# A change to a kernel

A Trainium2 kernel in raw Bass. Each change is traced through the code before it is run; then its result is given, and at the end why.

## The inputs

From the reference program:

~~~python
D_MODEL = 1024
BATCH = 1
SEQ = 256
DEPTH = 2
SSD_EXPAND = 2
SSD_INNER = SSD_EXPAND * D_MODEL
SSD_HEAD_DIM = 64
SSD_HEADS = SSD_INNER // SSD_HEAD_DIM
SSD_GROUPS = 4
SSD_STATE = 128
SSD_CONV = 5
SSD_CHUNK = 128
SSD_CONV_CH = SSD_INNER + 2 * SSD_GROUPS * SSD_STATE
DIFF_HEAD_DIM = 64
DIFF_HEADS = D_MODEL // (2 * DIFF_HEAD_DIM)
DIFF_WIDTH = DIFF_HEADS * 2 * DIFF_HEAD_DIM
Q_BLOCK = 128
ROPE_THETA = 10000.0
MEM_TOKENS = 256
CROSS_HEADS = 4
CROSS_HEAD_DIM = D_MODEL // CROSS_HEADS
CROSS_WIDTH = CROSS_HEADS * CROSS_HEAD_DIM
N_BRANCH = 3
IN_COLS = (SSD_INNER + SSD_CONV_CH + 2 * SSD_HEADS + 4 * DIFF_WIDTH
           + 2 * CROSS_WIDTH + N_BRANCH * D_MODEL)
DEEPNORM_ALPHA = (2 * DEPTH) ** 0.25
DEEPNORM_BETA = (8 * DEPTH) ** -0.25
NORM_EPS = 1e-5
N_META = 16
CONV_GROUPS = 8
CONV_GROUP_DIM = 64
D_CONV = CONV_GROUPS * CONV_GROUP_DIM
CONV_WIDTH = 3
MLA_HEADS = 8
QK_NOPE = 64
QK_ROPE = 32
V_HEAD = 64
Q_LORA = 256
KV_LORA = 128
NEG_INF = -1e30
def setup_inputs(seed=0):
    out = dict(first_inputs(seed))
    for name, value in second_inputs(seed + 1).items():
        if name != "x":
            out[name + "_2"] = value
    return out
def setup_inputs(seed=0):
    import zlib
    import numpy as np
    out = dict(_drawn_inputs(seed))
    spreads = {}
    factors = {'mem': 6.403,
     'conv_b': 8.0,
     'd_skip': 8.0,
     'ssd_norm_w': 8.0,
     'diff_lam': 8.0,
     'diff_norm_w': 8.0,
     'w_mem_kv': 6.037,
     'w_br_cross': 6.103,
     'gate_b': 8.0,
     'ln_g': 3.697,
     'ln_b': 3.611,
     'mix_b_gate_2': 8.0,
     'q_norm_g_2': 8.0,
     'kv_norm_g_2': 8.0}
    for name, (base, spread) in spreads.items():
        noise = np.random.default_rng([zlib.crc32(name.encode()), seed]).standard_normal(out[name].shape)
        drawn = base * np.exp(spread * noise) if base else spread * noise
        out[name] = __import__('jax').numpy.asarray(drawn.astype(out[name].dtype))
    for name, factor in factors.items():
        out[name] = (out[name] * factor).astype(out[name].dtype)
    return out
~~~

## The kernel

This version passes the check below. Parts that the changes do not touch are left out, as marked.

~~~python
import math
from contextlib import ExitStack
import concourse.bass as bass
from concourse import mybir
import numpy as np
F32 = mybir.dt.float32
F32R = mybir.dt.float32r
I32 = mybir.dt.int32
ACT = mybir.ActivationFunctionType
ALU = mybir.AluOpType
AXX = mybir.AxisListType.X
ds = bass.ds
P = 128
D = 1024
KT = D // P
DEPTH = 2
SEQ = 256
META = 16
TOK2 = META + SEQ
TOK_TILES = [(0, 128), (128, 128), (256, 16)]
SSD_INNER, SSD_HEADS, GROUPS, HEADS_PER_GROUP = 2048, 32, 4, 8
# ... lines 22 to 33 left out
SUB = 4
# ... lines 35 to 37 left out
D_FF = 2816
FT = D_FF // P
# ... lines 40 to 45 left out
PB_CONVB, PB_NORM, PB_GATE, PB_LNG, PB_LNB, PB_DNW = 0, 24, 40, 64, 72, 80
PB_ROWS = 81
PA_ROWS = CONV_TAPS * CONV_TILES
PC_LNG, PC_LNB, PC_GATE, PC_CONV, PC_QN, PC_KVN = 0, 24, 48, 64, 76, 78
PC_ROWS = 79
K_ID = 0
K_MU = K_ID + P
K_ML = K_MU + 2 * P
K_ONES = K_ML + 2 * P
K_MEAN = K_ONES + P
# ... lines 56 to 62 left out
K_EPS = K_INV + 1
K_SUB = K_EPS + 2
K_COLS = K_SUB + P
PARAM_LOADS = 1 + DEPTH * 18
RAW = 2
# ... lines 68 to 73 stand in the diff
A_H, B_H, C_H, D_H = 0, 32, 64, 76
BASE2_Q, BASE2_H = DEPTH * L1_Q, SETUP_H + DEPTH * L1_H
L2_Q, L2_H = 46, 92
DN_Q = 11
M1_Q, M3_Q, M4_Q, M5_Q, F2_Q = 17, 21, 25, 27, 29
M1_H, M3_H, M4_H, M5_H, F2_H = 26, 34, 54, 62, 66
# ... lines 80 to 121 left out
def build(nc, a):
    ctx = ExitStack()
    with ctx:
        def sb(name, shape, dt=F32):
            return ctx.enter_context(nc.sbuf_tensor(name, shape, dt))
# ... lines 127 to 132 left out
        w_hi = sb("w_hi", [P, PARTS, KT, P], F32R)
        w_lo = sb("w_lo", [P, PARTS, KT, P], F32R)
        const = sb("const", [P, K_COLS])
        xT = sb("xT", [P, KT, TOK2])
        x_hi = sb("x_hi", [P, KT, TOK2], F32R)
        x_lo = sb("x_lo", [P, KT, TOK2], F32R)
        mem_hi = sb("mem_hi", [P, KT, SEQ], F32R)
# ... lines 140 to 144 left out
        scratch, scratch_r = overlaid("scratch", [P, SCRATCH])
        pa_all = sb("pa_all", [P, DEPTH, PA_ROWS])
# ... lines 147 to 152 stand in the diff
        skip = sb("skip", [P, DEPTH, 16])
        cosT = sb("cosT", [P, SEQ])
        sinT = sb("sinT", [P, SEQ])
# ... lines 156 to 160 left out
        norm_bias = sb("norm_bias", [P, KT])
        stats = sb("stats", [P, 64])
        ps = [ctx.enter_context(nc.psum_tensor(f"ps{i}", [P, 512], F32)) for i in range(8)]
        def view(buf, at, n, w):
            return buf[:, at:at + n * w].rearrange("p (n w) -> p n w", w=w)
        ident = const[:, K_ID:K_ID + P]
# ... lines 167 to 178 left out
        lat_sq = view(big, 1024 + 8 * TOK2, 3, TOK2)
        y_conv = view(big, FT * TOK2, 4, TOK2)
# ... lines 181 to 186 stand in the diff
            def __call__(self, n, w):
                v = view(scratch, self.at, n, w)
# ... lines 189 to 191 left out
        cut = Cut()
# ... lines 193 to 197 left out
        cut = Cut()
        conv_in = cut(6, SEQ + 4)
# ... lines 200 to 211 left out
        cut = Cut()
# ... lines 213 to 221 left out
        cut = Cut(8192)
        part = cut(6, SEQ)
        m_sum = cut(2, SEQ)
        cut = Cut()
# ... lines 226 to 231 stand in the diff
        b_in, c_in, cu = cut(4, TOK2), cut(4, TOK2), cut(4, TOK2 + 4)
        lat_raw, lat, lat_rs = cut(3, TOK2), cut(3, TOK2), cut(3, TOK2)
# ... lines 234 to 238 left out
        out_tok = view(big, 0, 2, D)
# ... lines 240 to 242 left out
        wr = [sem(f"weights_in{i}") for i in range(RAW)]
        hi_ready = sem("weights_hi_ready")
        lo_ready = sem("weights_lo_ready")
        gd = sem("tile_done")
# ... lines 247 to 262 stand in the diff
            return w.rearrange("l (k p) c -> l p k c", p=P)
# ... lines 264 to 269 left out
        def _(sp):
# ... lines 271 to 332 left out
            def feed_forward(l, Q, up, down):
                with sp.Fori(0, FT // 2) as i:
                    for u in range(2):
                        cols(Q + i, u, l, up, u * D_FF + i * 256)
                with sp.Fori(0, 2) as i:
                    for u in range(6):
                        cols(Q + i * 3 + DN_Q, u, l, down, (u // 3) * 256 + i * 512, (u % 3) * 8, DOWN_KT[u % 3])
            with sp.Fori(0, DEPTH) as l:
# ... lines 341 to 346 left out
                with sp.Fori(0, 4) as i:
# ... lines 348 to 352 left out
                    sp.dma_start(w_ukv, wcols("w_ukv_2", l, 0, 1, i * 256, 256)).then_inc(S["mla_weights"], 16)
# ... lines 354 to 356 left out
                        unit(L + i + M4_Q, u, l, (0, 4, 0, 2 * P, "w_br_conv_2", 0, c), (4, 4, 0, 2 * P, "w_br_mla_2", 0, c))
# ... lines 358 to 377 stand in the diff
            with pool.Fori(0, DEPTH) as l:
                pool.memset(y_sum, 0.0)
                with pool.Fori(0, 4 * GROUPS // 2) as p:
                    for t in range(2):
                        pool.drain()
# ... lines 383 to 389 stand in the diff
            mm = pe.matmul
            def bank(T, k):
                pe.wait_ge(gf[k % 2], T + k // 2 + 1)
# ... lines 393 to 398 left out
            def read(T, k):
                pe.wait_ge(gf[k % 2], T + k // 2 + 2)
            def split(Q, p):
                pe.wait_ge(lo_ready, 4 * Q + p + 1 + LO_CREDIT)
            def passes(out, s, j, x, xj, first, last):
                wh, wl, xh, xl = w_hi[:, s, j, :], w_lo[:, s, j, :], x[0][:, xj, :], x[1][:, xj, :]
                mm(out, wh, xh, start=first, stop=False)
                mm(out, wh, xl, start=False, stop=False)
                return mm(out, wl, xh, start=False, stop=last)
            def proj(Q, T, k, p, x, n=SEQ, j0=0, nk=KT):
                bank(T, k)
                split(Q, p)
                for j in range(j0, j0 + nk):
                    m = passes(ps[k % 2][:, 0:n], p % PARTS, j, x, j, j == j0, j == j0 + nk - 1)
                return m.then_inc(gd, 1)
            x1 = (x_hi[:, :, META:TOK2], x_lo[:, :, META:TOK2])
# ... lines 415 to 435 stand in the diff
            def turn(srcs):
                nonlocal k
                pe.wait_ge(gf[k % 2], k // 2 + 1)
# ... lines 439 to 457 left out
            tri_le, tri_ge = mu[:, 0:P], ml[:, P:2 * P]
# ... lines 459 to 469 stand in the diff
                    for d, t, parts in ((0, 0, ((tri_le, 0),)), (0, 1, ((ones, 0), (tri_le, 1))),
                                        (1, 1, ((tri_ge, 1),)), (1, 0, ((ones, 1), (tri_ge, 0)))):
                        c = slice(d * SSD_HEADS, (d + 1) * SSD_HEADS)
# ... lines 473 to 478 left out
                    mm(rows_out[:, P:SEQ], a_tok[:, 1, fwd], tri_le, start=False, stop=True)
                    mm(rows_out[:, SEQ:2 * SEQ], a_tok[:, 1, bwd], ml, start=True, stop=False)
                    mm(rows_out[:, SEQ:SEQ + P], a_tok[:, 0, bwd], tri_ge, start=False, stop=True).then_inc(S["row_done"], 1)
# ... lines 482 to 492 stand in the diff
                        pe.wait_ge(S["cum_ready"], l + 1)
                        pe.wait_ge(S["row_ready"], l + 1)
# ... lines 495 to 635 left out
                def project_out(Q, T, NL, x, n, merged):
                    pe.wait_ge(S["merged_ready"], merged + 3)
                    for o in range(2):
                        bank(T, o)
                        split(Q, o)
                        for j in range(KT - 2):
                            passes(ps[o][:, 0:n], o, j, x, j, j == 0, False)
                    pe.wait_ge(S["merged_ready"], merged + 4)
                    for o in range(2):
# ... lines 645 to 680 stand in the diff
                for n in range(4):
                    for u in range(3):
                        for o in range(2):
                            if u == 0:
                                bank(T + FT, 2 * n + o)
                            p = 6 * n + 2 * u + o
                            split(Q + DN_Q, p)
                            if n == o == 0:
                                pe.wait_ge(S["h_ready"], f * FT + 8 * u + DOWN_KT[u])
                            for j in range(DOWN_KT[u]):
# ... lines 691 to 716 stand in the diff
                mm(ps[2][:, 0:TOK2], ones, lat_sq[:, 1, :], start=False, stop=True)
                mm(ps[3][:, 0:TOK2], ones, lat_sq[:, 2, :], start=True, stop=True).then_inc(S["lsum_done"], 1)
                read(T, 3)
# ... lines 720 to 776 left out
                with pe.Fori(0, 2) as i:
                    pe.wait_ge(S["mla_ready"], l * 4 + 5)
                    Q, T = L + i + M4_Q, LH + i * 4 + M4_H
                    for p in range(4):
                        proj(Q, T, 2 * p, p, y2, TOK2, 0, 4)
# ... lines 782 to 795 stand in the diff
                return act.activation(out, in_, f, **kw)
            def copy(out, in_, scale=1.0):
                return act.activation(out, in_, ACT.Copy, scale=scale)
            def done(T, k):
                act.wait_ge(gd, T * 2 + k + 1)
            def split(Q, p):
                if p % 2 == 0:
                    act.wait_ge(wr[p // 2 % RAW], (Q + p // PARTS + 1) * UNIT_INC)
                copy(w_hi[:, p % PARTS, :, :], raw[:, p // 2 % RAW, :, (p % 2) * P:(p % 2 + 1) * P]).then_inc(hi_ready, 1)
# ... lines 805 to 810 stand in the diff
                for h in range(2):
                    act.wait_ge(S["centred"], NL * 2 + h + 1)
                    t = slice(2 * h, 2 * h + 2)
                    fn(squares[:, t, 0:n], xT[:, t, c], ACT.Square).then_inc(S["sq_ready"], 1)
# ... lines 815 to 828 stand in the diff
            taps, pb_, pc_ = [t[:, :, :].rearrange("p l n -> p (l n)") for t in (pa_all, pb_all, pc_all)]
# ... lines 830 to 837 left out
            for f in range(KT):
                done(0, k)
                copy(mem_hi[:, f, :], ps[k % 2][:, 0:SEQ]).then_inc(S["mem_hi_ready"], 1)
                k += 1
# ... lines 842 to 847 stand in the diff
            m.then_inc(S["sel_ready"], 1)
            act.wait_ge(S["lam_dot"], 1)
            fn(stats[:, 4:8], stats[:, 0:4], ACT.Exp).then_inc(S["lam_exp"], 1)
# ... lines 851 to 864 left out
            with act.Fori(0, DEPTH) as l:
                L, LH = l * L1_Q, l * L1_H + SETUP_H
                for g in range(GROUPS):
                    Q, T, G = L + g * 4 + A_Q, LH + g * 8 + A_H, l * GROUPS + g
                    def conv_tanh(j):
# ... lines 870 to 872 left out
                        fn(xbc_t[:, j % 2, :], xbc[:, j, :], ACT.Tanh).then_inc(S["conv_tanh"], 1)
                    zeros = view(const, K_CAUS2, 6, 2)
                    copy(conv_in[:, :, 0:2], zeros)
# ... lines 876 to 882 stand in the diff
                           bias=pb_[:, ds(l * PB_ROWS + first + PB_CONVB, 1)]).then_inc(S["first_tap"], 1)
# ... lines 884 to 943 left out
                    def evac(k, out, scale=1.0):
                        done(T, k)
                        copy(out, ps[k % 2][:, 0:SEQ], scale).then_inc(gf[k % 2], 1)
# ... lines 947 to 999 left out
                for c in range(8):
# ... lines 1001 to 1003 left out
                    copy(y_hi[:, 4 * c:4 * c + 4, :], y_all[:, 4 * c:4 * c + 4, :]).then_inc(S["y_hi_ready"], 1)
                with act.Fori(0, 4) as i:
                    Q, T = L + i * 2 + C_Q, LH + i * 3 + C_H
                    for p, k in ((4, 0), (5, 1), (6, 0), (7, 1), (8, 2), (9, 3), (10, 4), (11, 5)):
# ... lines 1008 to 1022 stand in the diff
                        fn(ff_t[:, j, :], ps[j][:, 0:TOK2], ACT.Tanh, scale=0.5).then_inc(S["ff_tanh"], 1)
                        split(Q + i, j + 4)
                    for j in range(2):
# ... lines 1026 to 1032 stand in the diff
                        square(T + FT, 4, TOK2)
                        square(T + FT, 5, TOK2)
                    n, u, o = r // 6, r % 6 // 2, r % 2
                    if u < 2:
# ... lines 1037 to 1053 stand in the diff
                evac(T, 3, kr_raw[0:QD, :], m=QD)
                split(Q, 7)
# ... lines 1056 to 1103 left out
                with act.Fori(0, 2) as i:
                    Q, T = L + i + M4_Q, LH + i * 4 + M4_H
                    for j in range(2):
                        for p in (2 * j, 2 * j + 1):
# ... lines 1108 to 1126 stand in the diff
            taps, pb_, pc_ = [t[:, :, :].rearrange("p l n -> p (l n)") for t in (pa_all, pb_all, pc_all)]
            def done(T, k):
                v.wait_ge(gd, T * 2 + k + 1)
            def read(T, k):
                v.wait_ge(gf[k % 2], T + k // 2 + 2)
            hh_f, conv_f, mla_f = h_hi.bitcast(F32), y2_hi[:, 0:4, :].bitcast(F32), y2_hi[:, 4:8, :].bitcast(F32)
            xh_f, wh_f = x_hi[:, :, :].bitcast(F32), w_hi[:, :, :, :].bitcast(F32)
            def flat(x):
                return x.rearrange("p a s -> p (a s)")
            def wide(x, n):
                return x.unsqueeze(1).to_broadcast([P, n, x.shape[1]])
# ... lines 1138 to 1140 left out
            def split(Q, p):
                v.wait_ge(hi_ready, 4 * Q + p + 1)
                tt(w_lo[:, p % PARTS, :, :], raw[:, p // 2 % RAW, :, (p % 2) * P:(p % 2 + 1) * P], wh_f[:, p % PARTS, :, :],
                   ALU.subtract).then_inc(lo_ready, 1)
# ... lines 1145 to 1147 left out
            for f in range(KT):
                v.wait_ge(S["mem_hi_ready"], f + 1)
                tt(mem_lo[:, f, :], ps[f % 2][:, 0:SEQ], mem_hi[:, f, :].bitcast(F32), ALU.subtract).then_inc(gf[f % 2], 1)
            for h in range(2):
                v.wait_ge(S["x_hi_ready"], 4 * h + 4)
                x_rest(h)
# ... lines 1154 to 1159 stand in the diff
            v.tensor_reduce(stats[:, 0:2 * DEPTH], lam_tmp.rearrange("p l (a c) -> p (l a) c", a=4)[:, 0:2 * DEPTH, :], AXX,
                            ALU.add).then_inc(S["lam_dot"], 1)
            v.wait_ge(S["lam_exp"], 1)
# ... lines 1163 to 1192 left out
            def sum_tile(T, NL, o, scale, n):
                if o == 0:
                    v.wait_ge(S["x_full"], NL + 1)
                done(T, o)
                c, p = slice(TOK2 - n, TOK2), ps[o % 2][:, 0:n]
                if o < SUB:
# ... lines 1199 to 1239 stand in the diff
            with v.Fori(0, DEPTH) as l:
# ... lines 1241 to 1425 left out
                with v.Fori(0, 4) as i:
# ... lines 1427 to 1440 left out
                    v.wait_ge(S["merged_hi"], l * 4 + i + 1)
                    tt(x_lo[:, ds(i * 2, 2), META:TOK2], m_sum, xh_f[:, ds(i * 2, 2), META:TOK2], ALU.subtract).then_inc(S["merged_ready"], 1)
                for o in range(KT):
# ... lines 1444 to 1475 stand in the diff
                for k in range(5):
# ... lines 1477 to 1575 left out
                for o in range(KT):
# ... lines 1577 to 1585 stand in the diff
        "w_uq_2", "kv_norm_g_2", "w_ukv_2", "w_br_conv_2", "w_br_mla_2", "w_o_2", "ffn2_w_up_2", "ffn2_w_down_2",
        "ln_g_2", "ln_b_2"]
# ... lines 1588 to 1594 stand in the diff
        arrays[f"in_{name}"] = v
# ... lines 1596 to 1602 left out
~~~

## The check

Each version is built for the chip and then run in the instruction-level simulator with its race detector on. The run must end, and the outputs must be finite and agree with the reference within bounds. A version can fail by a data race, a semaphore race, a deadlock, NaN or inf, wrong values, a read of memory that it has not written, or a refusal by the build. The simulator fills memory that was never written with NaN and refuses most reads of bytes that still belong to an earlier tile.

## Change 1, to the kernel above

~~~diff
--- before.py
+++ after.py
@@ -68,6 +68,7 @@
 PARTS = 4
 UNIT_INC = 32
 LO_CREDIT = 3
+WARM = 30
 SETUP_H = 15
 L1_Q, L1_H = 42, 80
 A_Q, B_Q, C_Q, D_Q = 0, 16, 32, 40
@@ -147,6 +148,8 @@
         pb_all = sb("pb_all", [P, DEPTH, PB_ROWS])
         pc_all = sb("pc_all", [P, DEPTH, PC_ROWS])
         w_dt = sb("w_dt", [P, DEPTH, KT, 2 * SSD_HEADS])
+        w_dt_hi = sb("w_dt_hi", [P, DEPTH, KT, 2 * SSD_HEADS], F32R)
+        w_dt_lo = sb("w_dt_lo", [P, DEPTH, KT, 2 * SSD_HEADS], F32R)
         dt_bias = sb("dt_bias_b", [P, DEPTH, 64])
         neg_a = sb("neg_a", [P, DEPTH, 64])
         skip_all = sb("skip_all", [P, DEPTH, SSD_HEADS])
@@ -181,6 +184,7 @@
         y2_lo = view(big_r, FT * TOK2, 8, TOK2)
         gate1 = view(gates, 0, 24, SEQ)
         gate2 = view(gates, 0, 16, TOK2)
+        out_bank = (ps[0], ps[1], ps[5], ps[6])
         class Cut:
             def __init__(self, at=0):
                 self.at = at
@@ -226,6 +230,7 @@
         part2, m_sum2 = cut(4, TOK2), cut(2, TOK2)
         cut = Cut()
         squares = cut(KT, TOK2)
+        x_sum, off_sum, sq_sum = cut(2, TOK2), cut(1, TOK2)[:, 0, :], cut(2, TOK2)
         off2, rstd, rstd_in = cut(1, TOK2)[:, 0, :], cut(1, TOK2)[:, 0, :], cut(1, TOK2)[:, 0, :]
         ff_t, ff_g, ff_h = cut(2, TOK2), cut(2, TOK2), cut(2, TOK2)
         cut = Cut()
@@ -247,16 +252,16 @@
         gf = [sem(f"bank_free{i}") for i in range(2)]
         out_done = sem("out_done")
         params_in = sem("params_in")
-        names = ("x_hi_ready mem_hi_ready rope_ready x_ready dt_done dt_pre dt_exp a_ready row_done row_hi row_ready cum_ready sel_ready first_tap conv_acc "
+        names = ("dt_hi_ready dt_lo_ready x_hi_ready mem_hi_ready rope_ready x_ready dt_done dt_pre dt_exp a_ready row_done row_hi row_ready cum_ready sel_ready first_tap conv_acc "
                  "conv_tanh conv_ready xs_turned xdt_ready cb_done bc_done expo_ready decay_ready w_ready y_done "
                  "y_gated y_squared sq_added ssq_done ssd_var ssd_rs ssd_ready "
                  "rot_done qk_ready s_done s_max p_ready mix_ready mix_turned mixT_ready pv_done o_squared osum_done "
                  "o_var o_rsq att_ready dg_tanh cg_tanh cs_done cs_max cp_ready cn_ready "
                  "cturned cT_ready cpv_done cross_ready "
-                 "y_hi_ready y_split merged_sum merged_hi merged_ready mean_done centred sq_ready off_done off_squared var_done var_ready rstd_ready ln_scaled bias_ready x_full "
+                 "y_hi_ready y_split merged_sum merged_hi merged_ready mean_done centred x_summed off_summed sq_summed sq_ready off_done off_squared var_done var_ready rstd_ready ln_scaled bias_ready x_full "
                  "ff_tanh h_hi_ready h_ready down_part mla_weights conv2_made mla_hi lat_squared lsum_done lvar_ready lrs_ready lat_ready "
                  "krot_done kr_ready qrot_done q_ready s2_done s2_masked s2_max "
-                 "lam_dot lam_exp nega_exp angles_ready p2_ready p2_norm p2_turned p2T_ready pv2_done mla_ready out_ready")
+                 "lam_dot lam_exp nega_exp angles_ready p2_ready p2_norm p2_turned p2T_ready pv2_done mla_ready x_out out_turned out_copied_act out_copied_dve")
         S = {n: sem(n) for n in names.split()}
         block = ctx.enter_context(nc.Block())
         def rows(w):
@@ -358,20 +363,21 @@
                 for u in range(4):
                     cols(L + M5_Q, u, l, "w_o_2", u * 256)
                 feed_forward(l, L + F2_Q, "ffn2_w_up_2", "ffn2_w_down_2")
-            for slot in range(RAW):
-                sp.wait_ge(lo_ready, 4 * (BASE2_Q + DEPTH * L2_Q) + 2 * slot + 1)
-                sp.sem_inc(wr[slot], UNIT_INC)
-            for t in range(2):
-                for b in range(2):
-                    sp.wait_ge(gf[b], BASE2_H + DEPTH * L2_H + t + 2)
-                sp.dma_start(a["out"][0, t * P:(t + 1) * P, :], out_tok[:, t, :]).then_inc(out_done, 16)
-            sp.wait_ge(out_done, 32)
+            sp.wait_ge(S["out_copied_act"], 1)
+            sp.dma_start(a["out"][0, 0:P, 0:512], out_tok[:, 0, 0:512]).then_inc(out_done, 16)
+            sp.wait_ge(S["out_copied_dve"], 1)
+            sp.dma_start(a["out"][0, P:2 * P, 0:512], out_tok[:, 1, 0:512]).then_inc(out_done, 16)
+            sp.wait_ge(S["out_copied_act"], 2)
+            sp.dma_start(a["out"][0, 0:P, 512:D], out_tok[:, 0, 512:D]).then_inc(out_done, 16)
+            sp.wait_ge(S["out_copied_dve"], 2)
+            sp.dma_start(a["out"][0, P:2 * P, 512:D], out_tok[:, 1, 512:D]).then_inc(out_done, 16)
+            sp.wait_ge(out_done, 64)
         @block.gpsimd
         def _(pool):
             def add_bias(NL, n):
                 pool.wait_ge(S["bias_ready"], NL + 1)
+                pool.wait_ge(S["x_ready"], NL * KT + KT + KT)
                 for o in range(KT):
-                    pool.wait_ge(S["x_ready"], NL * KT + KT + o + 1)
                     x = xT[:, o, TOK2 - n:TOK2]
                     m = pool.tensor_tensor(x, x, norm_bias[:, o:o + 1].to_broadcast([P, n]), ALU.add)
                 m.then_inc(S["x_full"], 1)
@@ -383,7 +389,7 @@
                         pool.wait_ge(S["y_squared"], l * 16 + p * 2 + t + 1)
                         pool.tensor_tensor(y_sum, y_sum, y_sq[:, t, :], ALU.add).then_inc(S["sq_added"], 1)
                 add_bias(l, SEQ)
-            with pool.Fori(0, 3 * DEPTH) as n:
+            with pool.Fori(0, 3 * DEPTH - 1) as n:
                 add_bias(n + DEPTH, TOK2)
         @block.tensor
         def _(pe):
@@ -415,21 +421,51 @@
             x2 = (x_hi, x_lo)
             mem = (mem_hi, mem_lo)
             y1, y2, hidden = (y_hi, y_lo), (y2_hi, y2_lo), (h_hi, h_lo)
-            def mean_part(T, o, n):
+            def first_three(Q, T, x, ready, n):
+                for o in range(2):
+                    bank(T, o)
+                for o in range(3):
+                    split(Q, o)
+                outs = (ps[0][:, 0:n], ps[1][:, 0:n], ps[6][:, 0:n])
+                for j in range(KT):
+                    pe.wait_ge(S["x_hi_ready"], ready + j + 1)
+                    for o, out in enumerate(outs):
+                        mm(out, w_hi[:, o, j, :], x[0][:, j, :], start=(j == 0), stop=False)
+                    for o, out in enumerate(outs):
+                        mm(out, w_lo[:, o, j, :], x[0][:, j, :], start=False, stop=False)
+                    pe.wait_ge(S["x_ready"], ready + j + 1)
+                    for o, out in enumerate(outs):
+                        m = mm(out, w_hi[:, o, j, :], x[1][:, j, :], start=False, stop=(j == KT - 1))
+                        if j == KT - 1:
+                            m.then_inc(gd, 1)
+            def mean_tiles(NL, n):
+                pe.wait_ge(S["x_summed"], NL + 1)
+                mm(ps[2][:, 0:n], const[:, K_SUB:K_SUB + P], x_sum[:, 0, 0:n], start=True, stop=True).then_inc(S["mean_done"], 1)
+            def off_first(NL, n):
+                pe.wait_ge(S["off_summed"], NL + 1)
+                mm(ps[4][:, 0:n], const[:, K_MEAN:K_MEAN + P], off_sum[:, 0:n], start=True, stop=False)
+            def square_first(NL, n):
+                pe.wait_ge(S["sq_summed"], NL + 1)
+                mm(ps[3][:, 0:n], const[:, K_MEAN:K_MEAN + P], sq_sum[:, 0, 0:n], start=True, stop=False)
+            def off_part(T, o, n):
                 read(T, o)
-                m = mm(ps[2][:, 0:n], const[:, K_SUB:K_SUB + P], xT[:, o, TOK2 - n:TOK2], start=(o == 0), stop=(o == SUB - 1))
-                if o == SUB - 1:
-                    m.then_inc(S["mean_done"], 1)
+                m = mm(ps[4][:, 0:n], const[:, K_MEAN:K_MEAN + P], xT[:, o, TOK2 - n:TOK2], start=False, stop=(o == KT - 1))
+                if o == KT - 1:
+                    m.then_inc(S["off_done"], 1)
             def square_part(NL, o, n):
-                pe.wait_ge(S["sq_ready"], NL * 6 + (o // 2 + 1 if o < SUB else o - 1))
-                m = mm(ps[3][:, 0:n], const[:, K_MEAN:K_MEAN + P], squares[:, o, 0:n], start=(o == 0), stop=(o == KT - 1))
+                pe.wait_ge(S["sq_ready"], NL * 6 + o - 1)
+                m = mm(ps[3][:, 0:n], const[:, K_MEAN:K_MEAN + P], squares[:, o, 0:n], start=False, stop=(o == KT - 1))
                 if o == KT - 1:
                     m.then_inc(S["var_done"], 1)
-            def off_part(T, o, n):
-                read(T, o)
-                m = mm(ps[4][:, 0:n], const[:, K_MEAN:K_MEAN + P], xT[:, o, TOK2 - n:TOK2], start=(o == SUB), stop=(o == KT - 1))
-                if o == KT - 1:
-                    m.then_inc(S["off_done"], 1)
+            def keep_warm(count):
+                for j in range(count):
+                    mm(ps[7][:, 0:SEQ], mem_hi[:, j % KT, 0:P], mem_hi[:, j % KT, :], start=True, stop=True)
+            def last_sums(T, NL, n):
+                off_part(T, 6, n)
+                square_part(NL, 6, n)
+                off_part(T, 7, n)
+                square_part(NL, 7, n)
+                keep_warm(WARM)
             pe.wait_ge(tabs_in, 16)
             pe.wait_ge(inputs_in, 32)
             k = 0
@@ -459,11 +495,15 @@
             with pe.Fori(0, DEPTH) as l:
                 L, LH = l * L1_Q, l * L1_H + SETUP_H
                 def dt_tiles():
-                    pe.wait_ge(S["x_full"], l + 1)
+                    pe.wait_ge(S["dt_lo_ready"], 1)
                     for t in range(2):
+                        out = ps[2 + t][:, 0:64]
                         for j in range(KT):
-                            m = mm(ps[2 + t][:, 0:64], xT[:, j, META + t * P:META + (t + 1) * P],
-                                   w_dt[:, ds(l, 1), j, :].rearrange("p a c -> p (a c)"), start=(j == 0), stop=(j == KT - 1))
+                            xh, xl = [x[:, j, META + t * P:META + (t + 1) * P] for x in (x_hi, x_lo)]
+                            wh, wl = [w[:, ds(l, 1), j, :].rearrange("p a c -> p (a c)") for w in (w_dt_hi, w_dt_lo)]
+                            mm(out, xh, wh, start=(j == 0), stop=False)
+                            mm(out, xh, wl, start=False, stop=False)
+                            m = mm(out, xl, wh, start=False, stop=(j == KT - 1))
                         m.then_inc(S["dt_done"], 1)
                 def cumulate():
                     pe.wait_ge(S["a_ready"], l + 1)
@@ -482,11 +522,10 @@
                 for g in range(GROUPS):
                     Q, T, G = L + g * 4 + A_Q, LH + g * 8 + A_H, l * GROUPS + g
                     if g == 0:
-                        pe.wait_ge(S["x_ready"], l * KT + KT)
-                    for k in range(9):
+                        first_three(Q, T, x1, l * KT, SEQ)
+                        dt_tiles()
+                    for k in range(3 if g == 0 else 0, 9):
                         proj(Q, T, k, k, x1)
-                        if g == 0 and k == 1:
-                            dt_tiles()
                     if g == 0:
                         cumulate()
                     if g == 0:
@@ -645,36 +684,17 @@
                         for j in range(KT - 2, KT):
                             m = passes(ps[o][:, 0:n], o, j, x, j, False, j == KT - 1)
                         m.then_inc(gd, 1)
-                    for o in range(KT):
-                        if o >= 2:
-                            proj(Q, T, o, o, x, n)
-                        if 0 < o <= SUB:
-                            mean_part(T, o - 1, n)
-                        if o == 6:
-                            for k in range(SUB):
-                                square_part(NL, k, n)
-                            off_part(T, 4, n)
-                            off_part(T, 5, n)
-                    for k in (4, 5):
-                        square_part(NL, k, n)
-                    for k in (6, 7):
-                        off_part(T, k, n)
-                    for k in (6, 7):
-                        square_part(NL, k, n)
+                    for o in range(2, KT):
+                        proj(Q, T, o, o, x, n)
+                        if o == 4:
+                            mean_tiles(NL, n)
+                    off_first(NL, n)
+                    square_first(NL, n)
+                    last_sums(T, NL, n)
                 project_out(L + D_Q, LH + D_H, l, x1, SEQ, l * 4)
-            def first_pair(Q, T, x, ready):
-                for o in range(2):
-                    bank(T, o)
-                    split(Q, o)
-                for j in range(KT):
-                    pe.wait_ge(S["x_ready"], ready + j + 1)
-                    m = [passes(ps[o][:, 0:TOK2], o, j, x, j, j == 0, j == KT - 1) for o in range(2)]
-                for o in range(2):
-                    m[o].then_inc(gd, 1)
             def feed_forward(f, Q, T, NL):
-                first_pair(Q, T, x2, NL * KT)
-                for k in (2, 3):
-                    proj(Q, T, k, k, x2, TOK2)
+                first_three(Q, T, x2, NL * KT, TOK2)
+                proj(Q, T, 3, 3, x2, TOK2)
                 with pe.Fori(0, FT // 2 - 1) as i:
                     for k in range(4):
                         proj(Q + i + 1, T + i * 2 + 2, k, k, x2, TOK2)
@@ -691,26 +711,17 @@
                                 k = 8 * u + j
                                 m = passes(ps[o][:, 0:TOK2], p % PARTS, j, hidden, k, k == 0, k == FT - 1)
                             m.then_inc(S["down_part"] if u < 2 else gd, 1)
-                        for o in (2 * n - 2, 2 * n - 1):
-                            if u == 0 and 0 <= o < SUB:
-                                mean_part(T + FT, o, TOK2)
-                            if u == 0 and o >= SUB:
-                                off_part(T + FT, o, TOK2)
-                            if u == 1 and o >= SUB:
-                                square_part(NL, o, TOK2)
-                        if u == 0 and n == 3:
-                            for o in range(SUB):
-                                square_part(NL, o, TOK2)
-                for o in (6, 7):
-                    off_part(T + FT, o, TOK2)
-                for o in (6, 7):
-                    square_part(NL, o, TOK2)
-            with pe.Fori(0, DEPTH) as l:
+                        if n == 2 and u == 0:
+                            mean_tiles(NL, TOK2)
+                off_first(NL, TOK2)
+                square_first(NL, TOK2)
+                last_sums(T + FT, NL, TOK2)
+            for l in range(DEPTH):
                 L, LH, NL = l * L2_Q + BASE2_Q, l * L2_H + BASE2_H, l * 3 + DEPTH
                 feed_forward(l * 2, L, LH, NL)
                 Q, T = L + M1_Q, LH + M1_H
-                first_pair(Q, T, x2, NL * KT + KT)
-                for k in range(2, 6):
+                first_three(Q, T, x2, NL * KT + KT, TOK2)
+                for k in range(3, 6):
                     proj(Q, T, k, k, x2, TOK2)
                 pe.wait_ge(S["lat_squared"], l + 1)
                 mm(ps[2][:, 0:TOK2], ones, lat_sq[:, 0, :], start=True, stop=False)
@@ -782,14 +793,12 @@
                         proj(Q, T, 2 * p + 1, p, y2, TOK2, 4, 4)
                 project_out(L + M5_Q, LH + M5_H, NL + 1, x2, TOK2, l * 4 + 4 * DEPTH)
                 feed_forward(l * 2 + 1, L + F2_Q, LH + F2_H, NL + 2)
-            pe.wait_ge(S["x_full"], 4 * DEPTH + 1)
-            T = BASE2_H + DEPTH * L2_H
-            for k in range(4):
-                pe.wait_ge(gf[k % 2], T + k // 2 + 1)
-                t, h = k // 2, k % 2
-                for j in range(4):
-                    m = pe.transpose(ps[k % 2][:, j * P:(j + 1) * P], xT[:, 4 * h + j, META + t * P:META + (t + 1) * P], ident)
-                m.then_inc(gd, 1)
+            for j in range(KT):
+                pe.wait_ge(S["x_out"], j + 1)
+                for t in range(2):
+                    m = pe.transpose(out_bank[2 * (j // 4) + t][:, j % 4 * P:(j % 4 + 1) * P], xT[:, j, META + t * P:META + (t + 1) * P], ident)
+                    if j % 4 == 3:
+                        m.then_inc(S["out_turned"], 1)
         @block.scalar
         def _(act):
             def fn(out, in_, f, **kw):
@@ -805,6 +814,8 @@
             def split_after(Q, T, k, p):
                 done(T, k)
                 split(Q, p)
+            def root_table():
+                fn(stats[:, 56:57], const[:, K_ONES:K_ONES + 1], ACT.Sqrt)
             def first_squares(NL, b_col, params, n):
                 copy(norm_bias[:, :], params[:, ds(b_col, KT)]).then_inc(S["bias_ready"], 1)
                 c = slice(TOK2 - n, TOK2)
@@ -815,14 +826,15 @@
             def square(T, o, n):
                 act.wait_ge(gf[o % 2], T + o // 2 + 2)
                 fn(squares[:, o, 0:n], xT[:, o, TOK2 - n:TOK2], ACT.Square).then_inc(S["sq_ready"], 1)
-            def layer_norm(T, NL, eps, n):
+            def layer_norm(NL, eps, n, last_split, final=False):
                 c = slice(TOK2 - n, TOK2)
-                for o in (6, 7):
-                    square(T, o, n)
                 act.wait_ge(S["off_done"], NL + 1)
                 fn(off2[:, 0:n], ps[4][:, 0:n], ACT.Square).then_inc(S["off_squared"], 1)
                 act.wait_ge(S["var_ready"], NL + 1)
                 fn(rstd_in[:, 0:n], rstd[:, 0:n], ACT.Sqrt, bias=const[:, K_EPS + eps:K_EPS + eps + 1]).then_inc(S["rstd_ready"], 1)
+                if final:
+                    return
+                last_split()
                 for o in range(KT):
                     act.wait_ge(S["ln_scaled"], NL * KT + o + 1)
                     fn(x_hi[:, o, c], xT[:, o, c], ACT.Identity, bias=norm_bias[:, o:o + 1]).then_inc(S["x_hi_ready"], 1)
@@ -842,6 +854,7 @@
             for h in range(2):
                 copy(x_hi[:, 4 * h:4 * h + 4, :], xT[:, 4 * h:4 * h + 4, :]).then_inc(S["x_hi_ready"], 4)
             act.wait_ge(params_in, 16 * PARAM_LOADS)
+            copy(w_dt_hi[:, :, :, :], w_dt[:, :, :, :]).then_inc(S["dt_hi_ready"], 1)
             fn(neg_a[:, :, :], neg_a[:, :, :], ACT.Exp).then_inc(S["nega_exp"], 1)
             for r in (0, SSD_HEADS):
                 m = copy(head_sel[r:r + SSD_HEADS, :], const[r:r + SSD_HEADS, K_ID + r:K_ID + r + SSD_HEADS])
@@ -876,7 +889,8 @@
                     copy(conv_in[:, :, 2 + SEQ:4 + SEQ], zeros)
                     for j in range(6):
                         done(T, j)
-                        copy(conv_in[:, j, 2:2 + SEQ], ps[j % 2][:, 0:SEQ]).then_inc(gf[j % 2], 1)
+                        bank = ps[6] if g == 0 and j == 2 else ps[j % 2]
+                        copy(conv_in[:, j, 2:2 + SEQ], bank[:, 0:SEQ]).then_inc(gf[j % 2], 1)
                         act.drain()
                         first = g * 4 + j if j < 4 else g + 16 + 4 * (j - 4)
                         fn(xbc[:, j, :], conv_in[:, j, 0:SEQ], ACT.Identity, scale=taps[:, ds(l * PA_ROWS + first, 1)],
@@ -1008,15 +1022,17 @@
                         split_after(Q, T, k, p)
                     act.wait_ge(S["merged_sum"], l * 4 + i + 1)
                     copy(x_hi[:, ds(i * 2, 2), META:TOK2], m_sum).then_inc(S["merged_hi"], 1)
-                for o in range(KT):
+                for o in range(KT - 1):
                     split_after(L + D_Q, LH + D_H, o, o + 4)
-                    if o == 5:
+                    if o == 4:
                         first_squares(l, l * PB_ROWS + PB_LNB, pb_, SEQ)
-                    if o == 6:
-                        square(LH + D_H, 4, SEQ)
-                        square(LH + D_H, 5, SEQ)
-                layer_norm(LH + D_H, l, 0, SEQ)
-            def feed_forward(f, Q, T, NL, b_col):
+                    if o >= 5:
+                        square(LH + D_H, o - 1, SEQ)
+                root_table()
+                for o in (6, 7):
+                    square(LH + D_H, o, SEQ)
+                layer_norm(l, 0, SEQ, lambda: split(L + D_Q, KT + 3))
+            def feed_forward(f, Q, T, NL, b_col, final=False):
                 with act.Fori(0, FT // 2) as i:
                     for j in range(2):
                         done(T + i * 2, j)
@@ -1026,7 +1042,7 @@
                         split_after(Q + i, T + i * 2, 2 + j, j + 6)
                         act.wait_ge(gf[j], T + i * 2 + 3)
                         copy(h_hi[:, ds(i * 2 + j, 1), :].rearrange("p a s -> p (a s)"), ff_h[:, j, :]).then_inc(S["h_hi_ready"], 1)
-                for r in range(4 * 6):
+                for r in range(4 * 6 - 1):
                     if r == 14:
                         first_squares(NL, b_col, pc_, TOK2)
                     if r == 18:
@@ -1037,17 +1053,21 @@
                         act.wait_ge(S["down_part"], f * 16 + (4 * n + 2 * u + o + 1))
                     else:
                         done(T + FT + n, o)
-                    split(Q + DN_Q, r + 4)
-                layer_norm(T + FT, NL, 1, TOK2)
-            with act.Fori(0, DEPTH) as l:
+                    if not final or r < 20:
+                        split(Q + DN_Q, r + 4)
+                root_table()
+                for o in (6, 7):
+                    square(T + FT, o, TOK2)
+                layer_norm(NL, 1, TOK2, lambda: split(Q + DN_Q, 4 * 6 + 3), final)
+            for l in range(DEPTH):
                 L, LH, NL, row = l * L2_Q + BASE2_Q, l * L2_H + BASE2_H, l * 3 + DEPTH, l * PC_ROWS
                 feed_forward(l * 2, L, LH, NL, row + PC_LNB)
                 Q, T = L + M1_Q, LH + M1_H
-                def evac(T, k, out, scale=1.0, m=P):
+                def evac(T, k, out, scale=1.0, m=P, bank=None):
                     done(T, k)
-                    copy(out, ps[k % 2][0:m, 0:TOK2], scale).then_inc(gf[k % 2], 1)
+                    copy(out, (bank or ps[k % 2])[0:m, 0:TOK2], scale).then_inc(gf[k % 2], 1)
                 for k in range(3):
-                    evac(T, k, lat_raw[:, k, :])
+                    evac(T, k, lat_raw[:, k, :], bank=ps[6] if k == 2 else None)
                     split(Q, k + 4)
                 act.drain()
                 fn(lat_sq, lat_raw, ACT.Square).then_inc(S["lat_squared"], 1)
@@ -1108,19 +1128,25 @@
                             split_after(Q, T, 2 * p + 1, p + 4)
                         act.wait_ge(S["merged_sum"], l * 4 + i * 2 + (4 * DEPTH + j + 1))
                         copy(x_hi[:, ds(i * 4 + 2 * j, 2), :], m_sum2).then_inc(S["merged_hi"], 1)
-                for o in range(KT):
+                for o in range(KT - 1):
                     split_after(L + M5_Q, LH + M5_H, o, o + 4)
-                    if o == 5:
+                    if o == 4:
                         first_squares(NL + 1, row + (PC_LNB + KT), pc_, TOK2)
-                    if o == 6:
-                        square(LH + M5_H, 4, TOK2)
-                        square(LH + M5_H, 5, TOK2)
-                layer_norm(LH + M5_H, NL + 1, 0, TOK2)
-                feed_forward(l * 2 + 1, L + F2_Q, LH + F2_H, NL + 2, row + (PC_LNB + 2 * KT))
-            T = BASE2_H + DEPTH * L2_H
-            for k in range(4):
-                done(T, k)
-                copy(out_tok[:, k // 2, (k % 2) * 512:(k % 2) * 512 + 512], ps[k % 2][:, :]).then_inc(gf[k % 2], 1)
+                    if o >= 5:
+                        square(LH + M5_H, o - 1, TOK2)
+                root_table()
+                for o in (6, 7):
+                    square(LH + M5_H, o, TOK2)
+                layer_norm(NL + 1, 0, TOK2, lambda: split(L + M5_Q, KT + 3))
+                feed_forward(l * 2 + 1, L + F2_Q, LH + F2_H, NL + 2, row + (PC_LNB + 2 * KT), l == DEPTH - 1)
+            def out_copy(k):
+                act.wait_ge(S["out_turned"], k + 1)
+                copy(out_tok[:, k % 2, (k // 2) * 512:(k // 2 + 1) * 512], out_bank[k][:, :]).then_inc(S["out_copied_act"], 1)
+            for o in range(KT):
+                act.wait_ge(S["ln_scaled"], (4 * DEPTH - 1) * KT + o + 1)
+                fn(xT[:, o, META:TOK2], xT[:, o, META:TOK2], ACT.Identity, bias=norm_bias[:, o:o + 1]).then_inc(S["x_out"], 1)
+            out_copy(0)
+            out_copy(2)
         @block.vector
         def _(v):
             tt, ts, stt = v.tensor_tensor, v.tensor_scalar, v.scalar_tensor_tensor
@@ -1154,6 +1180,8 @@
             v.sem_inc(S["x_full"], 1)
             v.wait_ge(params_in, 16 * PARAM_LOADS)
             v.wait_ge(tabs_in, 16)
+            v.wait_ge(S["dt_hi_ready"], 1)
+            tt(w_dt_lo[:, :, :, :], w_dt[:, :, :, :], w_dt_hi[:, :, :, :].bitcast(F32), ALU.subtract).then_inc(S["dt_lo_ready"], 1)
             li = lam_in.rearrange("p l (a b c) -> p (l a) b c", a=2, b=2)
             tt(lam_tmp.rearrange("p l (a c) -> p (l a) c", a=4)[:, 0:2 * DEPTH, :], li[:, :, 0, :], li[:, :, 1, :], ALU.mult)
             v.drain()
@@ -1199,41 +1227,81 @@
                     stt(xT[:, o, c], xT[:, o, c], scale, p, ALU.mult, ALU.add).then_inc(gf[o % 2], 1)
                 else:
                     tt(xT[:, o, c], xT[:, o, c], p, ALU.add).then_inc(gf[o % 2], 1)
+            def sum_first(NL, n):
+                c = slice(TOK2 - n, TOK2)
+                v.drain()
+                tt(x_sum[:, :, 0:n], xT[:, 0:2, c], xT[:, 2:4, c], ALU.add)
+                v.drain()
+                tt(x_sum[:, 0, 0:n], x_sum[:, 0, 0:n], x_sum[:, 1, 0:n], ALU.add).then_inc(S["x_summed"], 1)
             def centre(NL, scale, n):
                 c = slice(TOK2 - n, TOK2)
                 v.wait_ge(S["mean_done"], NL + 1)
+                t = xT[:, SUB:KT, c]
+                stt(t, t, scale, wide(ps[2][:, 0:n], KT - SUB), ALU.mult, ALU.subtract)
                 for h in range(2):
                     t = xT[:, 2 * h:2 * h + 2, c]
                     tt(t, t, wide(ps[2][:, 0:n], 2), ALU.subtract).then_inc(S["centred"], 1)
-                t = xT[:, SUB:KT, c]
-                stt(t, t, scale, wide(ps[2][:, 0:n], KT - SUB), ALU.mult, ALU.subtract)
                 v.drain()
-            def layer_norm(NL, g_col, b_col, params, n):
+            def sum_squares(NL, n):
+                c = slice(TOK2 - n, TOK2)
+                v.drain()
+                tt(off_sum[:, 0:n], xT[:, 4, c], xT[:, 5, c], ALU.add).then_inc(S["off_summed"], 1)
+                v.wait_ge(S["sq_ready"], NL * 6 + 2)
+                tt(sq_sum[:, :, 0:n], squares[:, 0:2, 0:n], squares[:, 2:4, 0:n], ALU.add)
+                v.drain()
+                v.wait_ge(S["sq_ready"], NL * 6 + 4)
+                tt(sq_sum[:, :, 0:n], sq_sum[:, :, 0:n], squares[:, 4:6, 0:n], ALU.add)
+                v.drain()
+                tt(sq_sum[:, 0, 0:n], sq_sum[:, 0, 0:n], sq_sum[:, 1, 0:n], ALU.add).then_inc(S["sq_summed"], 1)
+            def layer_norm(NL, g_col, b_col, params, n, last_split, final=False):
                 c = slice(TOK2 - n, TOK2)
                 def less_offset(o):
                     t = xT[:, o:o + 2, c]
                     tt(t, t, wide(ps[4][:, 0:n], 2), ALU.subtract)
+                def scaled(o):
+                    stt(xT[:, o, c], xT[:, o, c], params[:, ds(g_col + o, 1)], rstd[:, 0:n], ALU.mult,
+                        ALU.mult).then_inc(S["ln_scaled"], 1)
+                def lower(o):
+                    v.wait_ge(S["x_hi_ready"], NL * KT + KT + o + 1)
+                    stt(x_lo[:, o, c], xT[:, o, c], params[:, ds(b_col + o, 1)], xh_f[:, o, c], ALU.add,
+                        ALU.subtract).then_inc(S["x_ready"], 1)
+                v.wait_ge(S["off_done"], NL + 1)
+                less_offset(0)
                 v.wait_ge(S["off_squared"], NL + 1)
-                less_offset(0)
                 v.wait_ge(S["var_done"], NL + 1)
                 tt(rstd[:, 0:n], ps[3][:, 0:n], off2[:, 0:n], ALU.subtract).then_inc(S["var_ready"], 1)
                 less_offset(2)
                 v.wait_ge(S["rstd_ready"], NL + 1)
                 v.reciprocal(rstd[:, 0:n], rstd_in[:, 0:n])
+                v.drain()
+                if final:
+                    for o in range(4):
+                        scaled(o)
+                    less_offset(4)
+                    less_offset(6)
+                    v.drain()
+                    for o in range(4, KT):
+                        scaled(o)
+                    return
+                scaled(0)
+                scaled(1)
                 less_offset(4)
+                lower(0)
+                scaled(2)
+                lower(1)
+                scaled(3)
+                lower(2)
                 less_offset(6)
-                v.drain()
-                def lower(o):
-                    v.wait_ge(S["x_hi_ready"], NL * KT + KT + o + 1)
-                    stt(x_lo[:, o, c], xT[:, o, c], params[:, ds(b_col + o, 1)], xh_f[:, o, c], ALU.add,
-                        ALU.subtract).then_inc(S["x_ready"], 1)
-                for o in range(KT):
-                    stt(xT[:, o, c], xT[:, o, c], params[:, ds(g_col + o, 1)], rstd[:, 0:n], ALU.mult,
-                        ALU.mult).then_inc(S["ln_scaled"], 1)
-                    if o >= 2:
-                        lower(o - 2)
-                lower(KT - 2)
-                lower(KT - 1)
+                scaled(4)
+                lower(3)
+                scaled(5)
+                lower(4)
+                scaled(6)
+                lower(5)
+                scaled(7)
+                lower(6)
+                lower(7)
+                last_split()
             v.wait_ge(S["rope_ready"], 1)
             for p in range(PARTS):
                 split(0, p)
@@ -1444,32 +1512,45 @@
                     if o == SUB:
                         centre(l, 2 * ALPHA, SEQ)
                     sum_tile(LH + D_H, l, o, 2 * ALPHA, SEQ)
-                    split(L + D_Q, o + 4)
-                layer_norm(l, l * PB_ROWS + PB_LNG, l * PB_ROWS + PB_LNB, pb_, SEQ)
-            def feed_forward(f, Q, T, NL, g_col, b_col):
-                with v.Fori(0, FT // 2) as i:
+                    if o == SUB - 1:
+                        sum_first(l, SEQ)
+                    if o == 6:
+                        sum_squares(l, SEQ)
+                    if o < KT - 1:
+                        split(L + D_Q, o + 4)
+                layer_norm(l, l * PB_ROWS + PB_LNG, l * PB_ROWS + PB_LNB, pb_, SEQ, lambda: split(L + D_Q, KT + 3))
+            def feed_forward(f, Q, T, NL, g_col, b_col, final=False):
+                def gated(i, third):
                     for j in range(2):
                         v.drain()
                         v.wait_ge(S["ff_tanh"], f * FT + i * 2 + j + 1)
                         stt(ff_g[:, j, :], ff_t[:, j, :], 1.0, ps[j][:, 0:TOK2], ALU.add, ALU.mult).then_inc(gf[j], 1)
                         split(Q + i, j + 4)
                     v.drain()
-                    for j in range(2):
+                    for j, up in enumerate((third, ps[1])):
                         done(T + i * 2, 2 + j)
-                        tt(ff_h[:, j, :], ff_g[:, j, :], ps[j][:, 0:TOK2], ALU.mult).then_inc(gf[j], 1)
+                        tt(ff_h[:, j, :], ff_g[:, j, :], up[:, 0:TOK2], ALU.mult).then_inc(gf[j], 1)
                         split(Q + i, j + 6)
                         v.wait_ge(S["h_hi_ready"], f * FT + i * 2 + j + 1)
                         tt(flat(h_lo[:, ds(i * 2 + j, 1), :]), ff_h[:, j, :], flat(hh_f[:, ds(i * 2 + j, 1), :]),
                            ALU.subtract).then_inc(S["h_ready"], 1)
+                gated(0, ps[6])
+                with v.Fori(1, FT // 2) as i:
+                    gated(i, ps[0])
                 for n in range(4):
                     for r in range(6):
                         if n == 2 and r == 2:
                             centre(NL, 4 * ALPHA, TOK2)
+                        if n == 3 and r == 2:
+                            sum_squares(NL, TOK2)
                         if r >= 4:
                             sum_tile(T + FT, NL, 2 * n + r - 4, 4 * ALPHA, TOK2)
-                        split(Q + DN_Q, 6 * n + r + 4)
-                layer_norm(NL, g_col, b_col, pc_, TOK2)
-            with v.Fori(0, DEPTH) as l:
+                        if n == 1 and r == 5:
+                            sum_first(NL, TOK2)
+                        if 6 * n + r < (20 if final else 4 * 6 - 1):
+                            split(Q + DN_Q, 6 * n + r + 4)
+                layer_norm(NL, g_col, b_col, pc_, TOK2, lambda: split(Q + DN_Q, 4 * 6 + 3), final)
+            for l in range(DEPTH):
                 L, LH, NL, row = l * L2_Q + BASE2_Q, l * L2_H + BASE2_H, l * 3 + DEPTH, l * PC_ROWS
                 feed_forward(l * 2, L, LH, NL, row + PC_LNG, row + PC_LNB)
                 Q, T = L + M1_Q, LH + M1_H
@@ -1577,9 +1658,17 @@
                     if o == SUB:
                         centre(NL + 1, 2 * ALPHA, TOK2)
                     sum_tile(LH + M5_H, NL + 1, o, 2 * ALPHA, TOK2)
-                    split(L + M5_Q, o + 4)
-                layer_norm(NL + 1, row + (PC_LNG + KT), row + (PC_LNB + KT), pc_, TOK2)
-                feed_forward(l * 2 + 1, L + F2_Q, LH + F2_H, NL + 2, row + (PC_LNG + 2 * KT), row + (PC_LNB + 2 * KT))
+                    if o == SUB - 1:
+                        sum_first(NL + 1, TOK2)
+                    if o == 6:
+                        sum_squares(NL + 1, TOK2)
+                    if o < KT - 1:
+                        split(L + M5_Q, o + 4)
+                layer_norm(NL + 1, row + (PC_LNG + KT), row + (PC_LNB + KT), pc_, TOK2, lambda: split(L + M5_Q, KT + 3))
+                feed_forward(l * 2 + 1, L + F2_Q, LH + F2_H, NL + 2, row + (PC_LNG + 2 * KT), row + (PC_LNB + 2 * KT), l == DEPTH - 1)
+            for k in (1, 3):
+                v.wait_ge(S["out_turned"], k + 1)
+                v.tensor_copy(out_tok[:, k % 2, (k // 2) * 512:(k // 2 + 1) * 512], out_bank[k][:, :]).then_inc(S["out_copied_dve"], 1)
 _INS = ["x", "mem", "positions", "w_in", "conv_w", "conv_b", "dt_bias", "a_log", "d_skip", "ssd_norm_w", "diff_lam",
         "diff_norm_w", "w_mem_kv", "w_br_ssd", "w_br_diff", "w_br_cross", "gate_b", "w_out", "ln_g", "ln_b",
         "meta_tokens_2", "ffn1_w_up_2", "ffn1_w_down_2", "mix_w_in_2", "mix_b_gate_2", "conv_w_2", "q_norm_g_2",
@@ -1588,7 +1677,7 @@
 def kernel(**inputs):
     import concourse.bacc as bacc
     from concourse.bass_utils import run_bass_kernel_spmd
-    nc = bacc.Bacc("TRN2", target_bir_lowering=False, num_devices=1)
+    nc = bacc.Bacc("TRN2", target_bir_lowering=False, num_devices=1, dynamic_dma_scratch_size=2048)
     arrays, args = {}, {}
     for name in _INS:
         v = np.ascontiguousarray(inputs[name])
~~~

### Trace

1. Inventory, in diff order.
- `WARM = 30`; `w_dt_hi`, `w_dt_lo` in SBUF, F32R `[P, 2, 8, 64]`.
- `out_bank` = ps0, ps1, ps5, ps6. `x_sum, off_sum, sq_sum` enter the scratch cut after `squares`.
- Semaphores for dt, sums and output are added.
- SP: the final `wr` increments go; four output DMAs follow `out_copied_act/dve`.
- Pool: `add_bias` waits once on `x_ready`; the last norm has no bias add.
- PE: `first_three` on ps0/ps1/ps6, split dt products, one-matmul mean, presummed offset and squares, `keep_warm` into ps7, unrolled second stack, output transposes by `x_out`.
- ACT: dt split, ps6 evacuations, `root_table`, deferred last split, final bias, two output copies.
- DVE: dt low part, presums, reordered norm, `gated`, two output copies.
- DMA scratch becomes 2048.

2. Space. Each new weight tensor holds 2·8·64·4 = 4096 bytes per partition, 8 KiB in all. The DMA scratch argument drops to 2048, against the 16 KiB carveout that the Trainium skill's SBUF page gives. The enlarged cut ends at (8+2+1+2+3+6)·272 = 5984 floats, while another cut already starts at 8192. Pool's block, printed in full, issues no DMA that would need more scratch.

3. Dt operands. ACT waits for `params_in`, writes `w_dt_hi` and increments `dt_hi_ready`. DVE waits for that, writes `w_dt_lo` and increments `dt_lo_ready`; PE waits for it. All four matmul operands are F32R. Is the bias present without `x_full`? ACT writes `x_hi` as xT plus bias, and `lower` uses the same bias column minus `x_hi`. `first_three` has waited for all eight `x_ready` counts, so dt reads a complete input.

4. Tile counts in `first_three`. At SSD layer 1, `ready` is 8: trip j=0 waits for `x_hi_ready` and `x_ready` 9, j=3 for 12, j=7 for 16. Norm 0 supplies 9 to 16. At the first feed-forward `ready` is 16, supplied by norm 1. Three `gd` increments come at j=7, matching k=0,1,2.

Tile 2 now lives in ps6. SSD evacuates it with `bank = ps[6] if g == 0 and j == 2`; the latent path passes `bank=ps[6] if k == 2`; feed-forward calls `gated(0, ps[6])`, and later trips use ps0. `proj` k=3 waits for tile 1 on `gf[1]`; k=4 waits for tiles 0 and 2 on `gf[0]`. No reader of the old location is printed.

5. Weight splits. `project_out` splits p=4 to 10 in its loop and p=11 later. The next `first_three` needs parts 0, 1, 2, that is p=8, 9, 10; part 3 is needed only by its later `proj`. Can ACT overwrite part 3 while tile 7 uses it? ACT has waited for `off_done`, issued by PE after that tile. Matmuls complete in program order by the Trainium skill's TensorE page, so the overwrite is ordered. DVE waited for tile 7 in `sum_tile`. p=11 is odd, so its raw slot was awaited at p=10.

In down projection r=0 to 22 makes p=4 to 26, and `last_split` makes 27. The final one stops at r=19, p=23, the last part used, so the removed artificial `wr` increments have no remaining consumer.

6. Possible cycle through the sums. In `project_out`, DVE makes `x_summed` after tile 3. PE completes tile 4, whose split ACT made at o=0, then issues the mean. DVE at o=4 centres after that; ACT then does the first squares. PE tile 6 waits for tile 4's release, which follows centring. At o=6 DVE waits for `sq_ready` +2, then +4; ACT supplies the latter from tiles 4 and 5 without needing DVE's split 10. PE can still finish tile 7.

For down projection `x_summed` comes at n=1,r=5; PE's mean at n=2,u=0; DVE centres at r=14; ACT makes squares 4 and 5 at r=18, and DVE sums them at r=20. The order has no cycle.

7. Sums themselves. Four tiles are added pairwise and multiplied once by `K_SUB`, replacing four accumulating products. `off_first` covers 4+5 and then 6, 7. `square_first` covers 0 to 5, followed by 6, 7. Each group starts once and stops at o=7, ps4 and ps3 being separate banks. `sq_ready` reaches six per norm. Drains separate the dependent DVE additions.

8. Norm read-after-write on DVE. Does `scaled(4)` see `less_offset(4)`? Between them `lower(2)` waits for ACT's tile 2, which waits for `scaled(2)`, issued after `less_offset(4)`. Likewise `lower(4)` depends on `scaled(4)`, issued after `less_offset(6)`, before `scaled(6)`. These waits carry the order through completion of a later DVE operation; ACT and DVE are strict FIFO in the Trainium skill's TensorE page.

9. Bank ps4. ACT waits for `off_done` and runs `fn(off2..., ps[4]..., ACT.Square)`. DVE now also waits only for `off_done` and runs `less_offset(0)`, reading ps4; `off_squared` follows it. Thus the two reads may overlap. The Trainium skill's PSUM page warns that ACT and DVE reads of one bank and quadrant collide on silicon. Neither access writes ps4, so no value changes by their order; a conflict check that covers reads would nevertheless reject this pair. This hazard stays open.

10. Bias and xT. Pool now waits for all lows before changing xT. Norms 0,1 come from its first loop and 2 to 6 from five later trips; norm 7 belongs to ACT. Earlier copying of `norm_bias` at o=4 is after tile 4, whose bank wait follows DVE's `sum_tile` 0 and its `x_full` wait. Pool has finished the old bias.

11. Output. `ln_scaled` supplies 57 to 64, as ACT waits. PE transposes xT by tile: at j=3 `out_turned` becomes 1 then 2, at j=7 becomes 3 then 4. k=0,2 select token tile 0 on ACT; k=1,3 select tile 1 on DVE. Each half goes to its matching DMA, and four completions total 64. Banks ps0 and ps1 were released before the norm.

12. `keep_warm` writes ps7 from already loaded `mem_hi`; no printed line reads that result. `root_table` writes stats column 56. Other users of that column and of ps5 to ps7 are left out.

13. Weighing. Counts, part reuse and dependent writes close. The riskiest new access is DVE's read of ps4 beside ACT's. It is read against read and alters no stored bytes, so the forecast is narrowly a pass; a data-race verdict for the bank conflict is the main alternative. For the new low weights, `pe.wait_ge(S["dt_lo_ready"], 1)` closes the first read.

Verdict before the run: it passes the check (chance of passing: 57 in 100).

### Result

The version failed with a data race.

~~~text
PsumBankConflict: PSUM bank conflict (core 0): Activation READ(ps4) and the earlier DVE READ(ps4) both use PSUM bank 4, partitions 0-31, and nothing orders them: the earlier instruction is DVE instruction #703 and engine Activation is only synchronized with DVE instructions through #702.
Prior Instruction I-17392 : DVE TensorTensor wait:S[off_done]>=R[DVE_tmp_15363] out=[dt.float32@xT_set+16:[[2176, 128], [272, 2], [1, 256]]] in=[dt.float32@xT_set+16:[[2176, 128], [272, 2], [1, 256]], dt.float32@ps4_set:[[512, 128], [0, 2], [1, 256]]] op=AluOpType.subtract 
Current Instruction I-13779 : ACT Activation wait:S[off_done]>=R[Activation_tmp_12045] out=[dt.float32@scratch_set+3536:[[10368, 128], [1, 256]]] in=[dt.float32@ps4_set:[[512, 128], [1, 256]], 0, 1, 0] func=ActivationFunctionType.Square  update:S[off_squared]++1
~~~

## Trying a fix

Step 9 found this fault. DVE #703 is `less_offset(0)`, reading ps4 after only `off_done`, while ACT's Square reads the same bank; ACT knows DVE through #702. The read of ps4 must again wait for `off_squared`, which ACT raises after its read and which implies `off_done`.

~~~diff
--- before.py
+++ after.py
@@ -1266,7 +1266,6 @@
                     stt(x_lo[:, o, c], xT[:, o, c], params[:, ds(b_col + o, 1)], xh_f[:, o, c], ALU.add,
                         ALU.subtract).then_inc(S["x_ready"], 1)
-                v.wait_ge(S["off_done"], NL + 1)
+                v.wait_ge(S["off_squared"], NL + 1)
                 less_offset(0)
-                v.wait_ge(S["off_squared"], NL + 1)
                 v.wait_ge(S["var_done"], NL + 1)
                 tt(rstd[:, 0:n], ps[3][:, 0:n], off2[:, 0:n], ALU.subtract).then_inc(S["var_ready"], 1)
~~~

Every DVE read of ps4 in `layer_norm` now follows ACT's completed Square, in all eight norms. ACT raises `off_squared` without waiting for anything that DVE does after `off_done`, so no cycle arises, and no count or space changes. The remaining risk is a second fault after norm 0, in the unrolled stack, in reused scratch or in left-out users of ps5 to ps7. The printed orders there close, so a pass is more likely. Chance of passing: 77 in 100.

The patched version passed the check.

The run confirms that the check accepts the kernel once `less_offset(0)` waits for `off_squared`; the patched version was not run on a chip. The patch cures the fault and adds no more order than the bank needs. It gives up only the early start of that subtract, beside ACT's Square, and keeps the rest of change 1.

## Why change 1 failed

The Trainium skill's PSUM page gives the rule that decides the case: two engines may not touch one PSUM bank and quadrant at the same time, reads included.

Before the change, the `off_squared` wait stood above `less_offset(0)` and protected ps4.

A run on a chip would be at risk wherever the two reads overlap: the page measures `PSUM_COLLISION` and status 1004 on 20 of 20 executes for such reads. This kernel on a chip: not run.

The trace in hindsight. Step 9 found the exact pair and then discounted it: "Neither access writes ps4, so no value changes by their order". The page it cites says that colliding readers mostly get wrong data, so `off2` and the offset-corrected `xT` could both be wrong although the bank's bytes stay intact. The step rightly said that "a conflict check that covers reads" would reject the pair.

Step 13 relied on the same reason, "alters no stored bytes", and ranked a pass above an open hazard. The printed code was enough for the opposite verdict: one count of `off_done` releases both engines, and the old order of the two DVE lines shows what the move removed.

The tile counts of step 4 and the wait reasoning of step 8 hold. The trace named no second fault, and the patched version showed none in the check.

To carry over. When a wait is moved below a PSUM read, check that every access by another engine to the same bank and quadrant is still ordered before or after that read; one increment that releases both engines orders neither. On trn2 two unordered reads can collide just as a read and a write do.
